# A change to a kernel

A Trainium2 kernel in Tile. Each change is traced through the code before it is run; then its result is given, and at the end why.

## The inputs

From the reference program:

~~~python
D_MODEL = 2048
BATCH = 1
SEQ = 256
DEPTH = 2
DEC_BATCH = 1
DEC_SEQ = 32
PAST_LEN = 512
CHUNK = 64
Q_BLOCK = 128
N_ATT_LAYERS = (DEPTH + 1) // 2
N_SSM_LAYERS = DEPTH // 2
H_FOX = 8
DH_FOX = D_MODEL // 16
W_FOX = H_FOX * DH_FOX
H_DIFF = 8
DK_DIFF = D_MODEL // 32
DV_DIFF = 2 * DK_DIFF
W_DIFF = H_DIFF * DV_DIFF
D_SSM = D_MODEL
GROUP_CH = 16
N_GROUPS = D_SSM // GROUP_CH
P_STATE = 64
EPS = 1e-6
NEG_INF = -1e30
FORGET_BIAS_INIT = 5.0
ALIBI_MAX_EXP = 8.0
ATT_SECTIONS = (W_FOX, W_FOX, W_FOX, H_FOX, W_FOX, H_DIFF * 2 * DK_DIFF, H_DIFF * 2 * DK_DIFF, W_DIFF, W_DIFF)
ATT_IN_COLS = 4 * W_FOX + H_FOX + 2 * H_DIFF * 2 * DK_DIFF + 2 * W_DIFF
kernel_name = 'hybrid_fox_diff_s5_stream_step'
_first_inputs = setup_inputs
_narrow_inputs = setup_inputs
~~~

The reference program's inputs, by name, type and shape:

~~~text
x_prompt: float32 [1, 256, 2048]
x_sample: float32 [1, 32, 2048]
cache_fox_k: float32 [1, 1, 512, 8, 128]
cache_fox_v: float32 [1, 1, 512, 8, 128]
cache_fox_logf: float32 [1, 1, 512, 8]
cache_diff_k: float32 [1, 1, 512, 8, 128]
cache_diff_v: float32 [1, 1, 512, 8, 128]
state_ssm_re: float32 [1, 1, 128, 64]
state_ssm_im: float32 [1, 1, 128, 64]
c_prompt: float32 [1, 2048]
c_sample: float32 [1, 2048]
norm_g: float32 [2, 2048]
w_mod: float32 [2, 2048, 6144]
b_mod: float32 [2, 6144]
w_in_att: float32 [1, 2048, 8200]
b_forget: float32 [1, 8]
w_out_att: float32 [1, 2048, 2048]
diff_lq1: float32 [1, 64]
diff_lk1: float32 [1, 64]
diff_lq2: float32 [1, 64]
diff_lk2: float32 [1, 64]
diff_subln_g: float32 [1, 128]
w_in_ssm: float32 [1, 2048, 4096]
ssm_a_re: float32 [1, 128, 64]
ssm_a_im: float32 [1, 128, 64]
ssm_b_re: float32 [1, 128, 64, 16]
ssm_b_im: float32 [1, 128, 64, 16]
ssm_c_re: float32 [1, 128, 16, 64]
ssm_c_im: float32 [1, 128, 16, 64]
ssm_d: float32 [1, 2048]
ssm_log_dt: float32 [1, 128]
w_glu: float32 [1, 2048, 2048]
b_glu: float32 [1, 2048]
w_out_ssm: float32 [1, 2048, 2048]
final_norm_g: float32 [2048]
~~~

## The kernel

This version passes the check below. Parts that the changes do not touch are left out, as marked.

~~~python
from contextlib import ExitStack
import numpy as np
import concourse.bass as bass
import concourse.tile as tile
from concourse import mybir
F32 = mybir.dt.float32
F32R = mybir.dt.float32r
AF = mybir.ActivationFunctionType
ALU = mybir.AluOpType
AXX = mybir.AxisListType.X
PSUM = bass.MemoryType.PSUM
DRAM = bass.MemoryType.DRAM
D = 2048
KT = D // 128
TP = 256
TS = 32
T = TP + TS
PAST = 512
H = 8
LC = 8
NJ = T // LC
JP = TP // LC
EPS = 1e-6
NEG = 1e30
MAGIC = 12582912.0
GELU_C = 0.7978845608028654
N_IN = 8200
COL = dict(qf=0, kf=1024, vf=2048, f=3072, zf=3080, qd=4104, kd=5128, vd=6152, zd=7176)
NST = 4
NHL = 2
class Plan:
    LINK = 0.1
    def __init__(self):
        self.at = dict(pe=0.0, act=0.0, dve=0.0, pool=0.0, sp=0.0, dma=0.0)
        self.written = {}
        self.read = {}
        self.base = {}
        self.last = 0.0
    @staticmethod
    def span(ap):
        dims = list(ap.ap)
        lo = ap.offset % dims[0][0] if dims[0][0] else ap.offset
        hi = lo
        for st, n in dims[1:]:
            if st < 0:
                lo += st * (n - 1)
            else:
                hi += st * (n - 1)
        return ap.tensor.name, lo, hi
    def note(self, book, ap, t):
        name, lo, hi = self.span(ap)
        L = book.setdefault(name, [])
        L.append((lo, hi, t))
        if len(L) > 64:
            del L[:32]
    def when(self, book, ap):
        name, lo, hi = self.span(ap)
        return max([t for a, b, t in book.get(name, ()) if a <= hi and lo <= b], default=0.0)
    def run(self, eng, cost, outs, ins, tail=0.0):
        t = self.at[eng]
        for a in ins:
            t = max(t, self.when(self.written, a) + self.LINK)
        for a in outs:
            t = max(t, self.base.get(a.tensor.name, 0.0), self.when(self.written, a), self.when(self.read, a))
        self.at[eng] = t + cost
        end = t + cost + tail
        for a in ins:
            self.note(self.read, a, end)
        for a in outs:
            self.note(self.written, a, end)
        self.last = max(self.last, end)
        return end
    def done(self, name):
        return max([x[2] for x in self.read.get(name, ())] + [x[2] for x in self.written.get(name, ())] + [0.0])
class Engine:
    def __init__(self, eng, name, plan):
        self.eng, self.name, self.plan = eng, name, plan
    def __getattr__(self, fn):
        f = getattr(self.eng, fn)
        def call(*a, **k):
            aps = [x for x in a if hasattr(x, "tensor")]
            out = k.get("out", aps[0] if aps else None)
            ins = [x for x in a if hasattr(x, "tensor") and x is not out]
            outs = [out]
            for n, x in k.items():
                if n == "accum_out" and x is not None:
                    outs.append(x)
                elif n != "out" and hasattr(x, "tensor"):
                    ins.append(x)
            self.cost(fn, out, ins, outs, k)
            return f(*a, **k)
        return call
    def cost(self, fn, out, ins, outs, k):
        p = self.plan
        n = 1
        for d in out.shape[1:]:
            n *= d
        if fn == "dma_start":
            t = max([p.when(p.written, a) for a in ins] + [p.at[self.name], p.base.get(out.tensor.name, 0.0)])
            p.at[self.name] = t + (0.45 if self.name != "pool" else 1.0)
            size = n * out.shape[0] * 4 / 360e3
            p.at["dma"] = max(p.at["dma"], t + 0.6) + size
            end = p.at["dma"] + 2.0
            p.note(p.written, out, end)
            for a in ins:
                p.note(p.read, a, end)
            p.last = max(p.last, end)
            return
        if self.name == "pe":
            r = ins[1] if len(ins) > 1 else ins[0]
            w = 1
            for d in r.shape[1:]:
                w *= d
            c = w * 0.00042 * (1 if r.dtype == F32R else 4) if fn == "matmul" else 0.107
            if fn == "matmul" and r.dtype != F32R and out.shape[0] <= 32:
                c /= 4
            c += 0.003
        elif self.name == "act":
            c = n * 0.000833 + 0.1 + (0.1 if len(outs) > 1 else 0)
        elif self.name == "dve":
            c = 0.07 + n * (0.00055 if fn in ("tensor_scalar", "tensor_copy", "memset") else 0.00105)
# ... lines 122 to 124 left out
class Pool:
    def __init__(self, pool, bufs, plan):
        self.pool, self.bufs, self.plan, self.ring = pool, bufs, plan, {}
    def tile(self, shape, dtype, name, tag=None):
        t = self.pool.tile(shape, dtype, tag=tag, name=name) if tag else self.pool.tile(shape, dtype, name=name)
        r = self.ring.setdefault(tag or name, [])
        if len(r) >= self.bufs:
            self.plan.base[t.tensor.name] = self.plan.done(r.pop(0))
        r.append(t.tensor.name)
        return t
class Keys(dict):
    def __init__(self, plan):
        self.plan = plan
    def add(self, key):
        self[key] = self.plan.last
class Tasks:
    MARGIN = 0.3
    BACKLOG = 4.0
    def __init__(self, plan):
        self.tasks = []
        self.plan = plan
        self.forced = False
    def add(self, gen, front=False, at=0.0):
        t = [gen, at]
        if front:
            self.tasks.insert(0, t)
        else:
            self.tasks.append(t)
        return t
    def step(self, n, force=False):
        p = self.plan
        done = 0
        for t in list(self.tasks):
            if done >= n:
                break
            if not force and p.at["pe"] < t[1]:
                continue
            if not force and max(p.at["act"], p.at["dve"]) > p.at["pe"] + self.BACKLOG:
                break
            p.last = 0.0
            try:
                r = next(t[0])
            except StopIteration:
                self.tasks.remove(t)
                done += 1
                continue
            if p.last or r != "w":
                t[1] = p.last + self.MARGIN - (r if isinstance(r, float) else 0.0)
                done += 1
        return done
    def until(self, cond, n=4):
        idle = 0
        while not cond():
            if self.step(n):
                idle = 0
                continue
            self.forced = True
            moved = self.step(1, force=True)
            self.forced = False
            idle = 0 if moved else idle + 1
            assert idle < 50, "side work waits for the main stream"
def build(tc, I, O):
    nc = tc.nc
    plan = Plan()
    pe, act, dve, pool, sp = (Engine(e, n, plan) for e, n in (
        (nc.tensor, "pe"), (nc.scalar, "act"), (nc.vector, "dve"), (nc.gpsimd, "pool"), (nc.sync, "sp")))
    def tpool(stack, name, bufs, **kw):
        return Pool(stack.enter_context(tc.tile_pool(name=name, bufs=bufs, **kw)), bufs, plan)
    with ExitStack() as ctx:
        const = tpool(ctx, "const", 1)
        wst = tpool(ctx, "wst", NST)
        whl = tpool(ctx, "whl", NHL)
        actp = tpool(ctx, "actp", 4)
        mxp = tpool(ctx, "mxp", 1)
# ... lines 199 to 202 left out
        earlyp = tpool(early, "earlyp", 1, side="right")
        side = Tasks(plan)
        ready = Keys(plan)
        banks = {"s0": 0.0, "s1": 0.0, "s2": 0.0}
        def mm(out, lhsT, rhs, start=True, stop=True):
            pe.matmul(out, lhsT=lhsT, rhs=rhs, start=start, stop=stop, skip_group_check=True)
        def TT(o, a, b, op, eng=dve):
            eng.tensor_tensor(o, a, b, op=op)
        def tsc(o, a, s1, s2=None, op0=ALU.mult, op1=ALU.add, eng=dve):
            if s2 is None:
                eng.tensor_scalar(out=o, in0=a, scalar1=s1, scalar2=None, op0=op0)
            else:
                eng.tensor_scalar(out=o, in0=a, scalar1=s1, scalar2=s2, op0=op0, op1=op1)
        bank_of = {}
        def take(shape, name):
            b = min(banks, key=banks.get)
            del banks[b]
            t = pside.tile(shape, F32, tag=b, name=name)
            bank_of[id(t)] = (b, t)
            return t
        def give(*ts):
            for t in ts:
                banks[bank_of.pop(id(t))[0]] = plan.done(t.tensor.name)
        def room(n=1):
            while sum(side.forced or t <= plan.at["pe"] for t in banks.values()) < n or len(banks) < n:
                yield "w"
        def wait(*keys):
            while not all(k in ready and (side.forced or ready[k] <= plan.at["pe"]) for k in keys):
                yield "w"
        def need(*keys):
            side.until(lambda: all(k in ready for k in keys))
        def cload(name, shape, p=const, eng=pool):
            t = p.tile(list(shape), F32, name="c_" + name)
            eng.dma_start(t, I[name])
            return t
# ... lines 238 to 242 left out
        ones = const.tile([128, 128], F32, name="ones")
        dve.memset(ones, 1.0)
        mhalf = const.tile([128, 1], F32, name="mhalf")
        dve.memset(mhalf, -0.5)
        modT = const.tile([128, 2, 48, 2], F32, name="modT")
        gate = const.tile([128, 2, KT, 2], F32, name="gate")
        scl = const.tile([128, 2, KT, 2], F32, name="scl")
        cs = earlyp.tile([128, KT, 32], F32, name="cs")
        dve.memset(cs, 0.0)
        th0 = earlyp.tile([128, KT, 2], F32, name="th0")
        act.activation(th0, cT, AF.Tanh, scale=0.5)
        tsc(th0, th0, 0.5, 0.5)
        TT(cs[:, :, 0:2], cT, th0, ALU.mult)
        nrm = const.tile([128, 3], F32, name="nrm")
        diag = const.tile([128, T], F32, name="diag")
        def rms_bcast(parts):
            ps = take([128, 512], "rms_ps")
            for i, t0 in enumerate((0, 128, T - 128)):
                for j, s in enumerate(parts):
                    mm(ps[:, i:i + 1], s[:, t0:t0 + 128], ones[:, 0:1], start=j == 0, stop=j == len(parts) - 1)
            tsc(nrm, ps[:, 0:3], 1.0 / D, EPS)
            pool.tensor_tensor(nrm, nrm, mhalf[:, 0:1].to_broadcast([128, 3]), op=ALU.pow)
            for i, (t0, c0, n) in enumerate(((0, 0, 128), (128, 0, 128), (256, 96, 32))):
                tsc(diag[:, t0:t0 + n], ident[:, c0:c0 + n], nrm[:, i:i + 1])
            give(ps)
            out = take([128, T], "rstd_ps")
            mm(out, ones, diag)
            return out
        jobs = []
        st_of, hl_of = {}, {}
        pos = dict(load=0, run=0)
        swap = {}
        def pump():
            while pos["load"] < len(jobs):
                k = swap.get(pos["load"], pos["load"])
                j = jobs[k]
                if j["kind"] == "fn":
                    j["fn"]()
                else:
                    if len(st_of) >= NST:
                        break
                    t = wst.tile([128, 4, 512], F32, tag="w", name="w")
                    sp.dma_start(t, j["src"])
                    st_of[k] = t
                pos["load"] += 1
        def split_one(k):
            st = st_of.pop(k)
            hi = whl.tile([128, 4, 512], F32R, tag="hi", name="hi")
            lo = whl.tile([128, 4, 512], F32R, tag="lo", name="lo")
            act.copy(hi, st)
            TT(lo, st, hi.bitcast(F32), ALU.subtract)
            hl_of[k] = (hi, lo)
        mod_gen = [None]
        def run_jobs(upto, n_side):
            while pos["run"] < upto:
                t = pos["run"]
                j = jobs[t]
                pump()
                ahead, k = 0, t
                while k < len(jobs) and ahead < NHL:
                    if jobs[k]["kind"] == "main":
                        if k not in hl_of and k in st_of:
                            split_one(k)
                            pump()
                        ahead += 1
                    k += 1
                if j.get("before"):
                    j["before"]()
                if j["kind"] == "main":
                    hi, lo = hl_of.pop(t)
                    g, c = j["group"], j["chunk"]
                    xh, xl = act_t[j["stage"], c]
                    first, last = j["first"], j["last"]
                    for n in range(4):
                        if first:
                            g["ps"][n] = pm.tile([128, 512], F32, tag="m", name="m")
                        ps = g["ps"][n]
                        for k in range(4):
                            a = hi[:, k, n * 128:(n + 1) * 128]
                            b = lo[:, k, n * 128:(n + 1) * 128]
                            mm(ps[:, 0:T], a, xh[:, k, :], start=first and k == 0, stop=False)
                            mm(ps[:, 0:T], a, xl[:, k, :], start=False, stop=False)
                            mm(ps[:, 0:T], b, xh[:, k, :], start=False, stop=last and k == 3)
                        if last:
                            plan.last = 0.0
                            g["evac"](n, ps[:, 0:T], c)
                        side.step(n_side)
                elif j["kind"] == "mod":
                    st = st_of[t]
                    m = j["mod"]
                    if j["i"] == 0:
                        if mod_gen[0] is not None:
                            side.until(lambda: "sb_free" in mod_gen[0])
                        m["ps"] = pside.tile([128, 512], F32, tag="mod", name="mod_ps")
                    for q in range(4):
                        mm(m["ps"][32 * q:32 * q + 32, :], cs[:, 4 * j["i"] + q, :], st[:, q, :],
                           start=j["i"] == 0, stop=j["i"] == 3)
                    del st_of[t]
                    if j["i"] == 3:
                        prev, mod_gen[0] = mod_gen[0], m
                        side.add(mod_fin(m, prev), True)
                    side.step(n_side)
                plan.last = plan.at["pe"]
                if j.get("key"):
                    ready.add(j["key"])
                pos["run"] = t + 1
        def mod_fin(m, prev):
            l, s = m["l"], m["s"]
            if prev:
                yield from wait(("mod", prev["l"], prev["s"]))
            sb = earlyp.tile([128, 512], F32, tag="modsb", name="modsb")
            act.copy(sb, m["ps"])
            m["sb_free"] = True
            yield
            yield from room()
            o = take([128, 4, 2], "modT_ps")
            for q in range(4):
                mm(o[:, q, :], sb[:, q * 128:(q + 1) * 128], sel[:, 0:2])
            sl = modT[:, l, 4 * s:4 * s + 4, :]
            TT(sl, o, bmodT[:, l, 4 * s:4 * s + 4].unsqueeze(2).to_broadcast([128, 4, 2]), ALU.add)
            give(o)
            q0 = 4 * (s % 4)
            if s // 4 == 1:
                dve.scalar_tensor_tensor(scl[:, l, q0:q0 + 4, :], sl, 1.0,
                                         gT[:, l, q0:q0 + 4].unsqueeze(2).to_broadcast([128, 4, 2]),
                                         op0=ALU.add, op1=ALU.mult)
            elif s // 4 == 2:
                tsc(gate[:, l, q0:q0 + 4, :], sl, 0.5 if l == 0 else 0.125)
            ready.add(("mod", l, s))
            yield
        def mod_jobs(l, s):
            m = dict(l=l, s=s)
            return [dict(kind="mod", mod=m, i=i,
                         src=I["w_mod"][l, 512 * i:512 * i + 512, 512 * s:512 * s + 512].rearrange(
                             "(k p) n -> p k n", p=128)) for i in range(4)]
        def main_job(wname, col0, c, group, stage, first=None, last=None, **kw):
            return dict(kind="main", group=group, chunk=c, stage=stage,
                        src=I[wname][512 * c:512 * c + 512, col0:col0 + 512].rearrange("(k p) n -> p k n", p=128),
                        first=c == 0 if first is None else first, last=c == 3 if last is None else last, **kw)
        def new_group(evac):
            return dict(ps=[None] * 4, evac=evac)
        act_t = {}
        def act_chunk(stage, c):
            hi = actp.tile([128, 4, T], F32R, tag="ah", name="ah")
            lo = actp.tile([128, 4, T], F32R, tag="al", name="al")
            act_t[stage, c] = (hi, lo)
            return hi, lo
        def act_split(stage, prev, keys, src, after=None):
            for c in range(4):
                yield from wait(("free", prev, c), *keys(c))
                hi, lo = act_chunk(stage, c)
                s = src(c)
                for i in range(0, 4, 2):
                    act.copy(hi[:, i:i + 2, :], s[:, i:i + 2, :])
                    TT(lo[:, i:i + 2, :], s[:, i:i + 2, :], hi[:, i:i + 2, :].bitcast(F32), ALU.subtract)
                ready.add((stage, c))
                if after:
                    after(c)
                yield
        PARTS = (("p", 0, TP), ("s", TP, T))
        MX = mxp.tile([128, 20, T], F32, name="MX")
        def slot(k):
            return k if k < 12 else k + 4
# ... lines 406 to 410 left out
        ssq = s0.tile([128, T], F32, name="ssq")
        rstd0 = s0.tile([128, T], F32, name="rstd0")
        wf = s0.tile([128, KT, 32], F32, name="wf")
        fsum = pc.tile([128, T], F32, name="fsum")
        def x_load():
            for i in range(4):
                sp.dma_start(MX[:, 4 * i:4 * i + 4, :], I["xT"][:, 4 * i:4 * i + 4, :])
        def x_stats():
            for k in range(KT):
                sq = s0.tile([128, T], F32, tag=f"hf{k % 2}", name="sq")
# ... lines 421 to 428 left out
            ps = rms_bcast([ssq])
            act.copy(rstd0, ps)
            give(ps)
            ready.add("rstd0")
            yield
        def h0_chunk(c):
            yield from wait("rstd0", ("mod", 0, 4 + c), ("mod", 0, c))
            hi, lo = act_chunk("h0", c)
            hfs = []
            for i in range(4):
                k = 4 * c + i
                t = s0.tile([128, T], F32, tag=f"ht{k % 2}", name="ht")
                hf = s0.tile([128, T], F32, tag=f"hf{i}", name="hf")
                hfs.append(hf)
                TT(t, MX[:, k, :], rstd0, ALU.mult)
                for b, (_, a0, a1) in enumerate(PARTS):
                    tsc(hf[:, a0:a1], t[:, a0:a1], scl[:, 0, k, b:b + 1], modT[:, 0, k, b:b + 1])
                act.copy(hi[:, i, :], hf)
                TT(lo[:, i, :], hf, hi[:, i, :].bitcast(F32), ALU.subtract)
                if c:
                    yield
# ... lines 450 to 457 left out
            if c == 0:
                act.copy(fsum, fps)
            else:
                TT(fsum, fps, fsum, ALU.add)
# ... lines 462 to 465 left out
        NPT = 24
        par_d = dram.tile([128, 64, NPT], F32, name="par_d")
        w1_d = dram.tile([KT, 128, 2, 4, 128], F32, name="w1_d")
        bb_d = dram.tile([128, 64, 2, 16], F32, name="bb_d")
        def views(PT):
            return dict(apr=PT[:, :, 0:9], api=PT[:, :, 9:18], a8x=PT[:, :, 18:20], fr=PT[:, :, 20],
                        fi=PT[:, :, 21], nfi=PT[:, :, 22], a8r=PT[:, :, 8])
        def disc(V, spt):
            def tt(n):
                return spt.tile([128, 64], F32, name="d_" + n)
# ... lines 476 to 478 left out
            eb = spt.tile([128, 1], F32, name="d_eb")
# ... lines 480 to 489 left out
            tsc(n_, n_, MAGIC, op0=ALU.add)
            tsc(n_, n_, MAGIC, op0=ALU.subtract)
            c1 = 6.28125
            c2 = float(np.float32(np.floor((2 * np.pi - c1) * 2 ** 21) / 2 ** 21))
# ... lines 494 to 509 left out
            for k in range(2, 9):
                p, q = k // 2, k - k // 2
                TT(s1, apr[:, :, p], apr[:, :, q], ALU.mult)
                TT(s2, api[:, :, p], api[:, :, q], ALU.mult)
                TT(apr[:, :, k], s1, s2, ALU.subtract)
                TT(s1, apr[:, :, p], api[:, :, q], ALU.mult)
                TT(s2, api[:, :, p], apr[:, :, q], ALU.mult)
# ... lines 517 to 524 left out
            yield
            tsc(r, apr[:, :, 1], 1.0, op0=ALU.subtract)
            ni = api[:, :, 1]
            TT(dt, r, ar, ALU.mult)
# ... lines 529 to 532 left out
            TT(mg, r, ai, ALU.mult)
            TT(dt, dt, mg, ALU.subtract)
            TT(fi, dt, s1, ALU.mult)
            tsc(nfi, fi, -1.0)
            ready.add("disc")
            yield
        def bbar(V, i, raw, p):
            o = p.tile([128, 4, 2, 16], F32, tag="bb%d" % (i % 2), name="bb")
            t = p.tile([128, 4, 2, 16], F32, tag="bbt", name="bbt")
            def f(a):
                return a[:, 4 * i:4 * i + 4].unsqueeze(2)
            TT(o, raw, f(V["fr"]).unsqueeze(3).to_broadcast([128, 4, 2, 16]), ALU.mult, pool)
            TT(t[:, :, 0, :], raw[:, :, 1, :], f(V["nfi"]).to_broadcast([128, 4, 16]), ALU.mult, pool)
            TT(t[:, :, 1, :], raw[:, :, 0, :], f(V["fi"]).to_broadcast([128, 4, 16]), ALU.mult, pool)
            TT(o, o, t, ALU.add, pool)
            return o
        def table(V, i, m, nk, parts, p, tag):
            out = []
            for ri, (a, b, op) in enumerate(parts):
                v = p.tile([128, 4, nk, 16], F32, tag=f"{tag}{ri}", name="v")
                t = p.tile([128, 4, nk, 16], F32, tag="tmpv", name="tmpv")
                for j, (o, (pw, mi)) in enumerate(((v, a), (t, b))):
                    TT(o, V[pw][:, 4 * i:4 * i + 4, 0:nk].unsqueeze(3).to_broadcast([128, 4, nk, 16]),
                       m[:, :, mi, :].unsqueeze(2).to_broadcast([128, 4, nk, 16]), ALU.mult,
                       dve if ri and j else pool)
                if op is None:
                    dve.scalar_tensor_tensor(v, v, -1.0, t, op0=ALU.mult, op1=ALU.subtract)
                else:
                    TT(v, v, t, op, pool)
# ... lines 562 to 564 left out
        def w1_build():
            yield from wait("rstd0")
            yield
            PT = s0.tile([128, 64, NPT], F32, name="PT0")
            V = views(PT)
# ... lines 570 to 573 left out
            for i in range(KT):
                for k in range(i, min(i + 2, KT)):
                    if k not in raws:
                        raws[k] = s0.tile([128, 4, 2, 16], F32, tag="raw%d" % (k % 2), name="raw")
# ... lines 578 to 581 left out
                bb = bbar(V, i, raws[i], s0)
                vs = yield from table(V, i, bb, 8, ((("apr", 0), ("api", 1), ALU.subtract),
                                                    (("apr", 1), ("api", 0), ALU.add)), s0, "v%d" % (i % 2))
                side.add(w1_store(i, vs, bb), at=plan.last)
        def w1_store(i, vs, bb):
            yield
            W1 = s0.tile([128, 2, 4, 128], F32, tag="W1%d" % (i % 2), name="W1")
            for ri in range(2):
                yield from room()
                ps = take([128, 4, 128], "w1_ps")
                for g in range(4):
                    pe.transpose(ps[:, g, :], vs[ri][:, g].rearrange("p k c -> p (k c)"), ident)
                yield
                act.copy(W1[:, ri], ps)
                give(ps)
                yield
# ... lines 598 to 604 left out
        def start_evac(kind, b):
            s = 128 ** -0.5 if kind == "qf" else 1.0
            def ev(n, ps, c):
                if n == 0 and c == 0:
                    qkv[kind, b] = qkvp.tile([128, 4, T], F32, tag="qkv", name="qkv")
                t = qkv[kind, b][:, n, :]
                if c == 0:
                    act.activation(t, ps, AF.Copy, scale=s)
                else:
                    dve.scalar_tensor_tensor(t, ps, s, t, op0=ALU.mult, op1=ALU.add)
                if c == 3 and n == 3:
                    ready.add((kind, b))
            return ev
        def qkv_evac(kind, b):
            def ev(n, ps, c):
                if n == 0:
                    need(("read", "f", b))
                    qkv[kind, b] = qkvp.tile([128, 4, T], F32, tag="qkv", name="qkv")
                act.activation(qkv[kind, b][:, n, :], ps, AF.Copy, scale=0.125 if kind == "qd" else 1.0)
                if n == 3:
                    ready.add((kind, b))
            return ev
        def z_evac(base):
            def ev(n, ps, c):
                k = base + n
                t = sc.tile([128, T], F32, tag="zt", name="zt")
                act.activation(t, ps, AF.Tanh, scale=0.5)
                dve.scalar_tensor_tensor(MX[:, k, :], t, 1.0, ps, op0=ALU.add, op1=ALU.mult)
                if n == 3:
                    ready.add(("sz", base // 4))
            return ev
        Fq = pc.tile([128, 2, H], F32, name="Fq")
        Fqs = pc.tile([128, 2], F32, name="Fqs")
        Fp_d = dram.tile([H, TP], F32, name="Fp_d")
        Fs_d = dram.tile([H, PAST + TS], F32, name="Fs_d")
        def forget():
            def ft(n, w, tag):
                return sc.tile([H, w], F32, tag=tag, name="f_" + n)
# ... lines 643 to 667 left out
            TT(p, p, w, ALU.mult)
            dve.scalar_tensor_tensor(e, v, 0.0, p, op0=ALU.min, op1=ALU.subtract)
            dve.tensor_copy(lfp, e[:, 0:TP])
            dve.tensor_copy(lfs[:, PAST:], e[:, TP:T])
# ... lines 672 to 680 left out
            for i in range(2):
                pe.transpose(ps[:, i, :], Fp[:, 128 * i:128 * i + 128], ident[0:H, 0:H])
            dve.tensor_copy(Fq, ps)
            give(ps)
# ... lines 685 to 689 left out
        bfor, tri, smask, distP, subg = (pc.tile(list(n), F32, name="c_" + str(i)) for i, n in enumerate(
            ([H, 1], [128, 128], [128, TS], [128, 3 * 128], [128, 1])))
        nlam = pc.tile([128, 1], F32, name="nlam")
        def params():
# ... lines 694 to 698 left out
            lqk = s0.tile([128, 4, 64], F32, name="lqk")
            pool.dma_start(lqk, I["lqk"].unsqueeze(0).to_broadcast([128, 4, 64]))
            pr = s0.tile([128, 2, 64], F32, name="lampr")
            ls = pc.tile([128, 2], F32, name="lams")
# ... lines 703 to 706 left out
            act.activation(ls, ls, AF.Exp)
            dve.scalar_tensor_tensor(nlam, ls[:, 1:2], -0.2, ls[:, 0:1], op0=ALU.add, op1=ALU.subtract)
            yield
        BATCHES = [(kd, b) for kd in "fd" for b in range(2)]
        VR, VS, CK, CV = {}, {}, {}, {}
        left = {}
        def part_done(kd, b, what):
            left[kd, b] = left.get((kd, b), 5) - 1
            if left[kd, b] == 0:
                ready.add(("done", kd, b))
        def s_read(kd, b):
            left["s", kd, b] = left.get(("s", kd, b), 6) - 1
            if left["s", kd, b] == 0:
                ready.add(("read", kd, b))
        def vrow_lane():
            for n, (kd, b) in enumerate(BATCHES):
# ... lines 723 to 726 left out
                VR[kd, b] = vr.tile([128, 2, 512], F32, tag="VR", name="VR")
                VS[kd, b] = vr.tile([TS, 512], F32, tag="VS", name="VS")
                for h in range(4):
                    yield from room()
                    ps = take([128, 3, 128], "vt_ps")
                    for i in range(2):
                        pe.transpose(ps[:, i, :], vT[:, h, 128 * i:128 * i + 128], ident)
                    pe.transpose(ps[0:TS, 2, :], vT[:, h, TP:T], ident)
                    yield
                    act.copy(VR[kd, b][:, :, 128 * h:128 * h + 128], ps[:, 0:2, :])
                    act.copy(VS[kd, b][:, 128 * h:128 * h + 128], ps[0:TS, 2, :])
                    give(ps)
                    ready.add(("vr", kd, b, h))
# ... lines 740 to 747 left out
        def put_p(hh, kd, orow, ln):
            yield from room()
            ps = take([128, 2, 128], "ot_ps")
            for i in range(2):
                pe.transpose(ps[:, i, :], orow[:, i, :], ident)
            k = hh + (8 if kd == "d" else 0)
            yield
# ... lines 755 to 762 left out
        def pt_pv(P, kd, b, h, ln):
            yield from room()
            ps = take([128, 3, 128], "pt_ps")
            for i in range(3):
                pe.transpose(ps[:, i, :], P[:, 128 * i:128 * i + 128], ident)
            yield
            PT = sc.tile([128, 3, 128], F32, tag="PT%d" % ln, name="PT")
            act.copy(PT, ps)
            give(ps)
            yield
# ... lines 773 to 776 left out
            mm(ps[:, 0, :], PT[:, 0, :], v[0])
            mm(ps[:, 1, :], PT[:, 1, :], v[0], stop=False)
            mm(ps[:, 1, :], PT[:, 2, :], v[1], start=False)
            return ps
        def fox_prompt(b, h, ln):
            hh = 4 * b + h
            q, k = qkv["qf", b], qkv["kf", b]
            Fb = sc.tile([128, TP], F32, tag="Fb%d" % ln, name="Fb")
            sp.dma_start(Fb, Fp_d[hh:hh + 1, :].to_broadcast([128, TP]))
            yield from room()
            S = take([128, 3 * 128], "S")
# ... lines 788 to 791 left out
            Fm = sc.tile([128, TP], F32, tag="PT%d" % ln, name="Fm")
            TT(Fm.rearrange("p (a c) -> p a c", a=2), Fb.rearrange("p (a c) -> p a c", a=2),
               tri.unsqueeze(1).to_broadcast([128, 2, 128]), ALU.add, pool)
            z = sc.tile([128, 3 * 128], F32, tag="z%d" % ln, name="z")
            yield
            for o, i, sub in ((0, 0, Fm[:, 0:128]), (128, 1, Fb[:, 0:128]), (256, 1, Fm[:, 128:256])):
                dve.scalar_tensor_tensor(z[:, o:o + 128], S[:, o:o + 128], Fq[:, i, hh:hh + 1], sub,
                                         op0=ALU.add, op1=ALU.subtract)
            give(S)
            nm = sc.tile([128, 2], F32, tag="nm%d" % ln, name="nm")
            dve.tensor_reduce(nm[:, 0:1], z[:, 0:128], axis=AXX, op=ALU.max, negate=True)
            dve.tensor_reduce(nm[:, 1:2], z[:, 128:384], axis=AXX, op=ALU.max, negate=True)
            yield
            sm = sc.tile([128, 2], F32, tag="sm%d" % ln, name="sm")
# ... lines 806 to 812 left out
            orow = sc.tile([128, 2, 128], F32, tag="Fb%d" % ln, name="orow")
# ... lines 814 to 820 left out
        def diff_prompt(b, h, ln):
# ... lines 822 to 825 left out
            S = [take([128, 3 * 128], "Sd%d" % m) for m in range(2)]
# ... lines 827 to 833 left out
            z = sc.tile([128, 2, 3 * 128], F32, tag="z%d" % ln, name="zd")
            nm = sc.tile([128, 2, 2], F32, tag="nm%d" % ln, name="nmd")
# ... lines 836 to 839 left out
            for i in range(2):
                dve.tensor_reduce(nm[:, i, :], z[:, :, tiles[i]], axis=AXX, op=ALU.max, negate=True)
            yield
            sm = sc.tile([128, 2, 2], F32, tag="smd%d" % ln, name="smd")
# ... lines 844 to 848 left out
            w = sc.tile([128, 2], F32, tag="wd%d" % ln, name="wd")
            r = sc.tile([128, 2, 2], F32, tag="r2%d" % ln, name="r2")
            r1 = sc.tile([128, 2], F32, tag="sm%d" % ln, name="r1")
# ... lines 852 to 860 left out
            orow = sc.tile([128, 2, 128], F32, tag="Fb%d" % ln, name="orow")
            ss = sc.tile([128, 2], F32, tag="nm%d" % ln, name="ss")
# ... lines 863 to 874 left out
        def sub_norm(ss, r1, n):
            tsc(ss, ss, 1.0 / 128, EPS, eng=pool)
            pool.tensor_tensor(ss, ss, mhalf[:, 0:1].to_broadcast([128, n]), op=ALU.pow)
            TT(r1, ss, r1, ALU.mult, pool)
        def prompt_lane(ln):
            for kd, b in BATCHES:
                if kd == "f":
                    yield from wait("F")
                yield from wait(("q" + kd, b), ("k" + kd, b))
                for h in (ln, ln + 2):
                    yield from (fox_prompt if kd == "f" else diff_prompt)(b, h, ln)
        def sample_lane():
            for n, (kd, b) in enumerate(BATCHES):
                ck = cache.tile([128, 4, PAST], F32, tag="CK", name="CK")
                cv = cache.tile([128, 4, 512], F32, tag="CV", name="CV")
                sp.dma_start(ck, I["k%sT" % kd][4 * b:4 * b + 4].rearrange("h d t -> d h t"))
                sp.dma_start(cv, I["cv" + kd][:, 512 * b:512 * b + 512].rearrange("(k p) c -> p k c", p=128))
                if kd == "f":
                    yield from wait("F")
                yield from wait(("q" + kd, b), ("k" + kd, b))
                yield from (fox_sample if kd == "f" else diff_sample)(b, ck, cv)
        def sample_scores(S, S2, q, k, ck, rows):
            for h in range(4):
                mm(S[32 * h:32 * h + 32, :], q[rows, h, TP:T], ck[rows, h, :])
            for h in range(4):
                mm(S2[32 * h:32 * h + 32, :], q[rows, h, TP:T], k[rows, h, TP:T])
        def sample_out(P, kd, b, cv, scale_fn):
# ... lines 902 to 904 left out
            for i in range(4):
                pe.transpose(ps[:, i, :], P[:, 128 * i:128 * i + 128], ident)
            pe.transpose(ps2, P[:, PAST:PAST + TS], ident)
            yield
            PT = sc.tile([128, 4, 128], F32, tag="bias_s", name="PTs")
            PT2 = sc.tile([TS, 128], F32, tag="PTs2", name="PTs2")
            act.copy(PT, ps)
            act.copy(PT2, ps2)
            give(ps, ps2)
            yield
# ... lines 915 to 917 left out
            for i in range(4):
                for h in range(4):
                    mm(o[32 * h:32 * h + 32, :], PT[:, i, 32 * h:32 * h + 32], cv[:, i, 128 * h:128 * h + 128],
                       start=i == 0, stop=False)
            for h in range(4):
                mm(o[32 * h:32 * h + 32, :], PT2[:, 32 * h:32 * h + 32], VS[kd, b][:, 128 * h:128 * h + 128],
                   start=False, stop=True)
            yield
            orow = sc.tile([128, 128], F32, tag="ors", name="ors")
# ... lines 927 to 930 left out
            ps = take([128, 4, TS], "ots_ps")
            pe.transpose(ps.rearrange("p h q -> p (h q)"), orow, ident)
            k0 = 4 * b + (8 if kd == "d" else 0)
            yield
# ... lines 935 to 943 left out
        def fox_sample(b, ck, cv):
            q, k = qkv["qf", b], qkv["kf", b]
            Fk = sc.tile([128, PAST + TS], F32, tag="bias_s", name="Fk")
# ... lines 947 to 954 left out
            z = sc.tile([128, PAST + TS], F32, tag="zs0", name="zs")
            for o, s, e in ((0, S, PAST), (PAST, S2, PAST + TS)):
                dve.scalar_tensor_tensor(z[:, o:e], s, Fqs[:, b:b + 1], Fk[:, o:e], op0=ALU.add, op1=ALU.subtract)
            give(S, S2)
            nm = sc.tile([128, 2], F32, tag="nms", name="nms")
            dve.tensor_reduce(nm[:, 0:1], z, axis=AXX, op=ALU.max, negate=True)
            yield
            act.activation(z, z, AF.Exp, bias=nm[:, 0:1], accum_out=nm[:, 1:2])
# ... lines 963 to 965 left out
            def scale(orow, o):
                act.activation(orow, o, AF.Copy, scale=nm[:, 1:2])
                return
                yield
            yield from sample_out(z, "f", b, cv, scale)
        def diff_sample(b, ck, cv):
            q, k = qkv["qd", b], qkv["kd", b]
            bi = sc.tile([128, PAST + TS], F32, tag="bias_s", name="bi")
            sp.dma_start(bi, I["biasS"][b])
            nm = sc.tile([128, 2], F32, tag="nms", name="nms")
            sm = sc.tile([128, 2], F32, tag="sms", name="sms")
            zz = [sc.tile([128, PAST + TS], F32, tag="zs%d" % m, name="zs") for m in range(2)]
            for m in range(2):
# ... lines 979 to 984 left out
                give(S, S2)
                dve.tensor_reduce(nm[:, m:m + 1], zz[m], axis=AXX, op=ALU.max, negate=True)
                yield
                act.activation(zz[m], zz[m], AF.Exp, bias=nm[:, m:m + 1], accum_out=sm[:, m:m + 1])
# ... lines 989 to 991 left out
            r = sc.tile([128, 2], F32, tag="rs", name="rs")
            w = sc.tile([128, 1], F32, tag="ws", name="ws")
# ... lines 994 to 997 left out
            def scale(orow, o):
                act.activation(orow, o, AF.Square, scale=r[:, 0:1], accum_out=nm[:, 0:1])
                yield
                sub_norm(nm[:, 0:1], r[:, 0:1], 1)
                yield
                act.activation(orow, o, AF.Copy, scale=r[:, 0:1])
# ... lines 1004 to 1006 left out
        late = [j for s in range(8, 12) for j in mod_jobs(0, s)] + [j for s in range(12) for j in mod_jobs(1, s)]
        jobs += modq[0][:2] + [dict(kind="fn", fn=x_load)] + modq[0][2:]
        swap.update({7: 9, 8: 7, 9: 8})
        for c in range(4):
            nxt = list(modq[c + 1]) if c < 3 else []
            for i, (kd, b, g) in enumerate(start_groups):
                jobs.append(main_job("w_in_att", COL[kd] + 512 * b, c, g, "h0", first=True, last=True))
                if i == 0:
                    jobs[-1]["before"] = (lambda c: lambda: need(("h0", c)))(c)
                jobs += nxt[:2]
                nxt = nxt[2:]
        rest0 = len(jobs)
        order = [(kd, b) for kd in ("zf", "zd") for b in range(2)] + [(kd, b) for b in range(2) for kd in ("qd", "kd", "vd")]
        for oi, (kd, b) in enumerate(order):
            g = new_group(z_evac((0 if kd == "zf" else 8) + 4 * b) if kd[0] == "z" else qkv_evac(kd, b))
            for c in range(4):
                jobs.append(main_job("w_in_att", COL[kd] + 512 * b, c, g, "h0"))
                if oi == len(order) - 1:
                    jobs[-1]["key"] = ("free", "h0", c)
                nl = 2 if len(jobs) % 5 == 0 else 1
                jobs += late[:nl]
                late = late[nl:]
        def op_evac(gi):
            def ev(n, ps, c):
                k = 4 * gi + n
                x1 = MX[:, slot(k), :].rearrange("p (s j) -> p s j", s=LC)
                if c == 2 and n == 0:
                    need(("x1in", gi))
                for b, (_, a0, a1) in enumerate(PARTS):
# ... lines 1036 to 1038 left out
                if c == 3:
                    sq = earlyp.tile([128, T], F32, tag="sq%d" % (k % 2), name="sq1")
# ... lines 1041 to 1049 left out
        ssq1 = const.tile([128, T], F32, name="ssq1")
        op0 = len(jobs)
        og = [new_group(op_evac(gi)) for gi in range(4)]
        for gi, c in [(gi, c) for gi in range(4) for c in range(3)] + [(gi, 3) for gi in range(4)]:
# ... lines 1054 to 1056 left out
            if gi == 3:
                jobs[-1]["key"] = ("free", "m0", c)
            if len(late) > 4:
                jobs += late[:1]
                late = late[1:]
        jobs += late
        op1 = len(jobs)
        def x_in(gi):
            s0_ = slot(4 * gi)
            sp.dma_start(MX[:, s0_:s0_ + 4, :], I["xP"][:, 4 * gi:4 * gi + 4, :])
            ready.add(("x1in", gi))
        def m0_after(c):
            if c < 3:
                x_in(c)
        def x_in3():
            x_in(3)
            return
            yield
        dve.memset(wf, 0.0)
        pump()
        side.add(x_stats())
        for c in range(4):
# ... lines 1079 to 1081 left out
        run_jobs(rest0, 3)
        side.until(lambda: not side.tasks)
        ps0.close()
        cache = tpool(pa, "cache", 1)
# ... lines 1086 to 1095 left out
        run_jobs(op0, 3)
        run_jobs(op1 - len(late) - 4, 3)
        need(("done", "d", 1), ("m0", 3))
        side.until(lambda: not side.tasks)
        pa.close()
        pd = ExitStack()
        sp1 = tpool(pd, "sp1", 1)
        sl2 = tpool(pd, "sl2", 2)
        NX = NJ + 2
        def pload(name, shape=(128, 64)):
            return cload(name, shape, sp1, sp)
        PT = sp1.tile([128, 64, NPT], F32, name="PT1")
        sp.dma_start(PT, par_d)
        V = views(PT)
        SZ = sp1.tile([128, KT, T], F32, name="SZ")
        X = sp1.tile([128, 32, 2, NX], F32, name="X")
# ... lines 1112 to 1117 left out
        sfin = sp1.tile([128, 64, 2, 2], F32, name="sfin")
        ud = dram.tile([KT, 128, T], F32, name="ud")
        yd = dram.tile([KT, 128, T], F32, name="yd")
        x1d = dram.tile([128, KT, T], F32, name="x1d")
        U = MX
        def h1_task():
            yield from wait("rstd1", *[("mod", 1, s) for s in range(8)])
            for c in range(4):
                hi, lo = act_chunk("h1", c)
                for i in range(4):
                    k = 4 * c + i
                    t = sl2.tile([128, LC, NJ], F32, tag="ht", name="ht1")
                    tf = t.rearrange("p s j -> p (s j)")
                    TT(tf, MX[:, slot(k), :], rstd1[0], ALU.mult)
                    for b, (j0, j1) in enumerate(((0, JP), (JP, NJ))):
                        tsc(t[:, :, j0:j1], t[:, :, j0:j1], scl[:, 1, k, b:b + 1], modT[:, 1, k, b:b + 1])
                    act.copy(hi[:, i, :], tf)
                    TT(lo[:, i, :], tf, hi[:, i, :].bitcast(F32), ALU.subtract)
                    if c:
# ... lines 1137 to 1142 left out
        def u_evac(gi):
            def ev(n, ps, c):
                k = 4 * gi + n
                if k == 0:
                    need(("h1", 3))
                act.copy(U[:, k, :], ps)
                if n == 3:
                    ready.add(("u", gi))
            return ev
        def z1_evac(gi):
            def ev(n, ps, c):
                k = 4 * gi + n
                t = sl.tile([128, T], F32, tag="zt", name="zt1")
                act.activation(t, ps, AF.Tanh, scale=0.5)
                dve.scalar_tensor_tensor(SZ[:, k, :], t, 1.0, ps, op0=ALU.add, op1=ALU.mult)
                if n == 3:
                    ready.add(("sz1", gi))
            return ev
        def state_in():
            for hf in range(2):
                if hf:
                    yield from wait("x0read")
                for i in range(8 * hf, 8 * hf + 8):
                    W1 = sl.tile([128, 2, 4, 128], F32, tag="W1", name="W1r")
                    sp.dma_start(W1, w1_d[i])
                    if i % 4 == 0:
# ... lines 1169 to 1172 left out
                        ug = sl.tile([128, 32, NJ], F32, tag="Ug", name="Ug")
# ... lines 1174 to 1194 left out
                for j in range(JP):
# ... lines 1196 to 1199 left out
                    t1 = sl3.tile([128, 32, 2, w], F32, tag="t1", name="t1")
                    t2 = sl3.tile([128, 32, 2, w], F32, tag="t2", name="t2")
# ... lines 1202 to 1214 left out
        NV = 3
        def out_tables():
            for i in range(KT):
# ... lines 1218 to 1221 left out
                raw = sl.tile([128, 4, 2, 16], F32, tag="raw%d" % (i % 2), name="raw1")
                bb = sl.tile([128, 4, 2, 16], F32, tag="bbr%d" % (i % 2), name="bbr")
# ... lines 1224 to 1226 left out
                bp = sl.tile([128, 4, 2, 2, 16], F32, tag="bp%d" % (i % 2), name="bp")
# ... lines 1228 to 1237 left out
        def in_chunks():
            for i in range(KT):
                yield from wait(("v2", i))
                yield from in_chunk(i, vt[i], bps.pop(i))
        def in_chunk(i, v2, bp):
# ... lines 1243 to 1250 left out
            kb = sl.tile([128, 8, 8, 16], F32, tag="kb", name="kb")
# ... lines 1252 to 1266 left out
        def state_out():
            for i in range(KT):
                yield from wait(("x", i // 8), ("v2", i))
                if i % 4 == 0:
                    Yg = sl.tile([128, 32, NJ], F32, tag="Yg", name="Yg")
# ... lines 1272 to 1297 left out
        def gelus():
            for i in range(4):
                yield from wait(("yd", i))
                yield from gelu(4 * i)
        def gelu(n0):
            yxs = {}
            for k in range(n0, n0 + 4):
                for kk in range(k, min(k + 2, n0 + 4)):
                    if kk not in yxs:
                        yxs[kk] = sl2.tile([128, T], F32, tag="ht", name="yx")
# ... lines 1308 to 1312 left out
                g1 = sl3.tile([128, T], F32, tag="g1", name="g1")
# ... lines 1314 to 1336 left out
        def glu_evac(gi):
            def ev(n, ps, c):
                k = 4 * gi + n
                t = sl.tile([128, T], F32, tag="zt", name="gt")
                act.activation(t, ps, AF.Tanh, scale=0.25, bias=hbglu[:, k:k + 1])
                dve.scalar_tensor_tensor(t, t, 1.0, U[:, k, :], op0=ALU.add, op1=ALU.mult)
                TT(SZ[:, k, :], t, SZ[:, k, :], ALU.mult)
                if n == 3:
                    sp.dma_start(MX[:, 4 * gi:4 * gi + 4, :], x1d[:, 4 * gi:4 * gi + 4, :])
                    ready.add(("glu", gi))
            return ev
        def fin_evac(gi):
            def ev(n, ps, c):
# ... lines 1350 to 1354 left out
                sq = sl3.tile([128, T], F32, tag="g1", name="sq2")
# ... lines 1356 to 1406 left out
def _slopes():
    return [2.0 ** -(h + 1) for h in range(H)]
# ... lines 1409 to 1432 left out
def host_in(x_prompt, x_sample, cache_fox_k, cache_fox_v, cache_fox_logf, cache_diff_k, cache_diff_v,
# ... lines 1434 to 1436 left out
    A = {}
    def ch(a):
        return a.reshape(a.shape[:-1] + (KT, 128))
    def grp(a):
        return a.reshape(64, 128).T
# ... lines 1442 to 1464 left out
    def ri(re, im):
        return np.stack([re, im], 2)
    def gp(a):
        return a.reshape(64, 128, -1).transpose(1, 0, 2)
# ... lines 1469 to 1476 left out
OUTS = dict(yT=(128, KT, T), kf=(H, 128, T), kd=(H, 128, T), vf=(T, H * 128), vd=(T, H * 128),
            logfT=(H, T), ssm=(128, 64, 2, 2))
def host_out(R):
    y = R["yT"].reshape(128, KT, LC, NJ).transpose(3, 2, 1, 0).reshape(T, D)
    res = {}
    def split(a):
        return a[None, None, :TP], a[None, None, TP:]
    fk = split(R["kf"].transpose(2, 0, 1))
# ... lines 1485 to 1488 left out
    s = R["ssm"]
    def st(r, w):
        return s[:, :, r, w].T.reshape(1, 1, 128, 64)
    out = [y[None, :TP], y[None, TP:]]
# ... lines 1493 to 1495 left out
def kernel(**inputs):
# ... lines 1497 to 1500 left out
    I = {n: nc.dram_tensor("in_" + n, a.shape, mybir.dt.from_np(a.dtype), kind="ExternalInput").ap()
         for n, a in arrays.items()}
    O = {n: nc.dram_tensor("out_" + n, s, F32, kind="ExternalOutput").ap() for n, s in OUTS.items()}
# ... lines 1504 to 1509 left out
~~~

## The check

Each version is built for the chip and then run in the instruction-level simulator with its race detector on. The run must end, and the outputs must be finite and agree with the reference within bounds. A version can fail by a data race, a semaphore race, a deadlock, NaN or inf, wrong values, a read of memory that it has not written, or a refusal by the build. The simulator fills memory that was never written with NaN and refuses most reads of bytes that still belong to an earlier tile. Tile gives a tile its slot at its first write; tiles of one tag take their slots in the order in which the code first writes them, while other ready work may be reordered; a deadlock over slots is found when the kernel is built.

## Change 1, to the kernel above

~~~diff
--- before.py
+++ after.py
@@ -285,31 +285,44 @@
                     sp.dma_start(t, j["src"])
                     st_of[k] = t
                 pos["load"] += 1
-        def split_one(k):
-            st = st_of.pop(k)
-            hi = whl.tile([128, 4, 512], F32R, tag="hi", name="hi")
-            lo = whl.tile([128, 4, 512], F32R, tag="lo", name="lo")
-            act.copy(hi, st)
-            TT(lo, st, hi.bitcast(F32), ALU.subtract)
-            hl_of[k] = (hi, lo)
+        split = dict(k=None, i=0, busy=0)
+        def split_step(t, force=False):
+            k = split["k"]
+            if k is None:
+                k = t
+                while k < len(jobs) and (jobs[k]["kind"] != "main" or k in hl_of):
+                    k += 1
+                if k >= len(jobs) or k not in st_of or len(hl_of) + split["busy"] >= NHL:
+                    return False
+            st = st_of[k]
+            if not force and plan.when(plan.written, st) > plan.at["pe"]:
+                return False
+            if split["k"] is None:
+                split["k"], split["i"] = k, 0
+                hl_of[k] = [whl.tile([128, 4, 512], F32R, tag=n, name=n) for n in ("hi", "lo")]
+            hi, lo = hl_of[k]
+            i = split["i"]
+            act.copy(hi[:, i, :], st[:, i, :])
+            TT(lo[:, i, :], st[:, i, :], hi[:, i, :].bitcast(F32), ALU.subtract)
+            split["i"] = i + 1
+            if i == 3:
+                del st_of[k]
+                split["k"] = None
+            return True
         mod_gen = [None]
         def run_jobs(upto, n_side):
             while pos["run"] < upto:
                 t = pos["run"]
                 j = jobs[t]
                 pump()
-                ahead, k = 0, t
-                while k < len(jobs) and ahead < NHL:
-                    if jobs[k]["kind"] == "main":
-                        if k not in hl_of and k in st_of:
-                            split_one(k)
-                            pump()
-                        ahead += 1
-                    k += 1
                 if j.get("before"):
                     j["before"]()
                 if j["kind"] == "main":
+                    while t not in hl_of or split["k"] == t:
+                        split_step(t, True)
+                        pump()
                     hi, lo = hl_of.pop(t)
+                    split["busy"] = 1
                     g, c = j["group"], j["chunk"]
                     xh, xl = act_t[j["stage"], c]
                     first, last = j["first"], j["last"]
@@ -326,6 +339,10 @@
                         if last:
                             plan.last = 0.0
                             g["evac"](n, ps[:, 0:T], c)
+                        split["busy"] = int(n < 3)
+                        if split_step(t + 1) and n < 2:
+                            split_step(t + 1)
+                        pump()
                         side.step(n_side)
                 elif j["kind"] == "mod":
                     st = st_of[t]
@@ -333,6 +350,7 @@
                     if j["i"] == 0:
                         if mod_gen[0] is not None:
                             side.until(lambda: "sb_free" in mod_gen[0])
+                        split_step(t)
                         m["ps"] = pside.tile([128, 512], F32, tag="mod", name="mod_ps")
                     for q in range(4):
                         mm(m["ps"][32 * q:32 * q + 32, :], cs[:, 4 * j["i"] + q, :], st[:, q, :],
~~~

### Trace

1. The diff, hunk by hunk.
 - `split_one(k)` is removed. It popped `st_of[k]`, made one hi/lo pair and split all [128, 4, 512] at once.
 - `split` and `split_step` are added. They use the same `whl` tags `hi`/`lo` (two slots each) and split one [128, 512] slice per call.
 - In `run_jobs`, the look-ahead loop over two mains goes. A forced loop comes in before `hl_of.pop(t)`, and `busy` becomes 1.
 - After each output block `n`, `busy`, one or two `split_step(t + 1)` calls and a `pump()` are added before `side.step`.
 - In a mod job with `i == 0`, one `split_step(t)` is added before `mod_ps` is made.
 - No shape, pool size, PSUM tag or hand-written semaphore changes.

2. Coverage of a pair. `i = split["i"]` runs over 0, 1, 2, 3. Each call writes `hi[:, i, :]` by ACT, then `lo[:, i, :]` by DVE from `st[:, i, :]` and that same hi slice. At `i == 3`, `del st_of[k]` and `split["k"] = None` follow. The matmuls read `hi[:, k, n*128:...]` for k = 0..3. Can they be emitted with slices missing? `while t not in hl_of or split["k"] == t` keeps calling with force until slice 3 of job t is written, so all four slices precede the pop. `hi, lo = hl_of.pop(t)` unpacks a list of two just as well as a tuple.

3. Can `split["k"]` be a later job while t has no pair? A start scans from its argument for the first main not in `hl_of`. A main at t passes t + 1 and a mod at t passes t, so pairs are opened in job order, one at a time. A later partial k therefore implies that every main from t up to k is already complete. The forced loop exits at once in that case.

4. Slots of `hi`/`lo`, steady state with consecutive mains t, t+1, t+2.
 - Nothing ahead when t starts: t popped, `busy` 1, `hl_of` empty. For a `last` job or not, after n = 0 there are two calls. The first opens t+1 because 0 + 1 < 2, giving slices 0 and 1. After n = 1 come slices 2 and 3, and t+1 is complete.
 - After n = 2: 1 + 1 = 2, so the call returns False.
 - After n = 3: `busy` = 0, 1 + 0 < 2, so t+2 opens with slice 0. This is the third pair over two slots. Its first write must wait for pair t to be released, and the final reads of pair t are the n = 3 matmuls, already emitted above.
 - Job t+1: popped, `busy` 1, `hl_of` holds partial t+2. After n = 0 come slices 1 and 2, after n = 1 slice 3. The second call then tries to open t+3 and fails on 1 + 1 = 2. After n = 3, t+3 opens.
 So at most two pairs have uses still to be emitted when a pair is first written. If the input is late and calls return False, fewer are open. No slot cycle arises.

5. Does a forced call meet `len(hl_of) + split["busy"] >= NHL` for ever? The previous main leaves `busy` as `int(3 < 3)` = 0. By step 3, if t has no pair then `hl_of` is empty. The test reads 0 >= 2, false.

6. Staging tiles and the swap. `st_of` now keeps a main tile until its fourth slice. The contents of `modq` lie in a part left out; the `h0_chunk(0)` wait on mods 4 and 0 suggests eight first mod jobs, which puts the first main at 9. With that layout, job 2 is the fn:
 - t=0: {0,1,3,4}; t=1: {1,3,4,5}; t=2 and 3: {3,4,5,6}.
 - t=4: load position 7 fetches job 9, {4,5,6,9}.
 - t=5: position 8 fetches 7, {5,6,9,7}; t=6: position 9 fetches 8, {6,9,7,8}.
 - t=7: {9,7,8,10}; t=8: {9,8,10,11}.
 Each job is loaded when its turn comes, though 9 holds a slot longer than before. The t=5 mod has `i == 0` and may split one slice of job 9. The rest come by force at t=9. Could the forced loop spin with `st_of` full and t missing? Away from the swap, loading is in job order and everything consumed is removed, so t is always among the oldest four.

7. Reuse of a `w` slot. `pump` makes a tile only when `len(st_of) < NST`. A main leaves `st_of` after its last ACT copy and DVE subtract are emitted, and a mod after its last matmul. The new DMA therefore follows every access of the tile whose slot it takes. The completion order of the ACT, DVE and PE readers comes from Tile's release dependencies, not from queue order, so no race is added by SP issuing the DMA earlier in program text.

8. Correction to step 6: `pump` also runs `fn` jobs, and it now runs inside a main. Does a moved `fn` overwrite data? The printed one is `x_load` at position 2, reached by the first `pump()` after two loads, exactly as before. Any further `fn` job is not printed.

9. Engine neighbours. At n = 3 the ACT copy opening t+2 waits for PE to finish pair t. Ahead of it on ACT is the evacuation of that block, where the job has one on ACT; behind it is side work. The matmuls it waits for depend on pair t and on earlier evacuations, all emitted earlier. Nothing behind that copy is needed by those matmuls. In the mod case, the copy may wait for a DMA whose slot was freed by earlier work. `side.until` for `sb_free` stands before it, so no required side work is trapped.

10. Operand legality. ACT reads fp32 SBUF and writes F32R SBUF; DVE reads two SBUF inputs, both starting at partition 0, so the different-quadrant hazard that the Trainium skill describes for VectorE does not arise. `hi[:, i, :].bitcast(F32)` has the same form as in `h0_chunk`. `plan.when(plan.written, st)` takes a tile as `Engine.cost` already does. The arithmetic per element is unchanged: hi rounded, lo = st − hi.

11. The plan's clocks change, so side tasks interleave differently. Could a side wait now fail? `until` forces progress, and in forced mode `wait` tests only that the key exists and `room` only that a bank was given back. Banks are still removed by `take` and returned by `give` after the last use. `plan.last` is zeroed before an evacuation, and the split comes after it, so keys set there are unaffected; at job end it is set to `plan.at["pe"]`. The guards between `w1_build` and `w1_store`, and within several lanes, are left out, so their independence of timing cannot be closed here.

12. Phase ends. When `k >= len(jobs)`, the call returns False. A pair left partial at the end of a `run_jobs` call stays in `split` and `hl_of`, and `whl` lives in `ctx`, so `ps0.close()` and `pa.close()` do not touch it. The next phase resumes it.

13. Weighing. No printed line yields a fault. The riskiest new access is slice 0 of the third hi/lo pair, written after block n = 3. It is closed by `split["busy"] = int(n < 3)` with the `>= NHL` test, since all reads of the older pair are emitted by then. The remaining risk is that altered side-task interleaving exposes an unseen tag reuse. The forecast is a pass.

Verdict before the run: it passes the check (chance of passing: 85 in 100).

### Result

The version passed the check.

## Why change 1 passed

A near version deadlocked:

~~~text
DeadlockException: Deadlock detected!
Tile hi_6950 (needed by I-6952, InstTensorCopy from kernel.py::91) is waiting for a slot of tag 'hi' (without tag= or offset=, a tile's tag is its name) of pool 'whl' (bufs=2); all of that tag's slots are held by hi_6793, hi_6862.
Tile w_6996 (needed by I-6997, InstDMACopy from kernel.py::91) is waiting for a slot of tag 'w' (without tag= or offset=, a tile's tag is its name) of pool 'wst' (bufs=4); all of that tag's slots are held by w_6847, w_6891, w_6901, w_6920.
If the tiles on a line above must be live at the same time, raise bufs= for their tag or give some of them another tag.
  line 1520, in kernel: with tile.TileContext(nc) as tc:
~~~

From that version to this one:

~~~diff
--- before.py
+++ after.py
@@ -286,5 +286,5 @@
                     st_of[k] = t
                 pos["load"] += 1
-        split = dict(k=None, i=0)
+        split = dict(k=None, i=0, busy=0)
         def split_step(t, force=False):
             k = split["k"]
@@ -293,5 +293,5 @@
                 while k < len(jobs) and (jobs[k]["kind"] != "main" or k in hl_of):
                     k += 1
-                if k >= len(jobs) or k not in st_of or len(hl_of) >= NHL:
+                if k >= len(jobs) or k not in st_of or len(hl_of) + split["busy"] >= NHL:
                     return False
             st = st_of[k]
@@ -323,4 +323,5 @@
                         pump()
                     hi, lo = hl_of.pop(t)
+                    split["busy"] = 1
                     g, c = j["group"], j["chunk"]
                     xh, xl = act_t[j["stage"], c]
@@ -339,4 +340,5 @@
                             plan.last = 0.0
                             g["evac"](n, ps[:, 0:T], c)
+                        split["busy"] = int(n < 3)
                         if split_step(t + 1) and n < 2:
                             split_step(t + 1)
~~~

The change breaks most easily at the third pair over `whl`'s two slots. Popping a pair from `hl_of` does not end its use, because output blocks still to be emitted read it. `len(hl_of) + split["busy"] >= NHL` counts that pair, and `split["busy"] = int(n < 3)` drops it only after the n = 3 matmuls are emitted.

The near version tests `len(hl_of) >= NHL` alone. From an empty start, with the staged input in time, t+1 is complete after n = 1. The call after n = 2 then sees 1 >= 2, false, and opens t+2 while the n = 3 matmuls of t are not yet emitted. Its message fits: `hi_6950`, needed by I-6952, waits while `hi_6793` and `hi_6862` hold both slots.

The message does not name the rest of the cycle. Likely the blocked copy holds back later side work on ACT, PE work placed before the n = 3 matmuls needs that work, and those matmuls must finish before the slot is freed. The wait of `w_6996` is likely a consequence, since staging tiles are freed only by splits or mod matmuls.

The deciding rule, from the code and the message, is that a tile may reuse a slot safely here only once every use of the old one is already emitted, unless nothing behind its first write is needed by the uses still to come.

On a chip. No chip run of this version is shown, and a pass in the simulator leaves that open.

The trace in hindsight. The forecast was right. Step 4 decided it: it ran the slots by hand, found the refusal after n = 2 (1 + 1 = 2) and the opening of t+2 only after n = 3. Step 9 added that the matmuls waited for are emitted before the copy. Step 6 rested on an inferred layout of `modq`, with the first main at 9. Step 8 left other `fn` jobs open, and step 11 left the guards in left-out side tasks open; the pass settles these for the schedule that was built. The trace did not work out what an opening before n = 3 would do; the near version's run shows that it deadlocks, though its message does not name the whole cycle.

To carry over. When a split or prefetch is moved inside the loop that still reads the popped tile, check that the slot count includes that tile until its last read is emitted, and run the count for each block of the loop.
